# A change to a kernel

A Trainium2 kernel in Tile. Each change is traced through the code before it is run; then its result is given, and at the end why.

## The inputs

From the reference program:

~~~python
D_MODEL = 2048
BATCH = 1
SEQ = 256
DEPTH = 2
CHUNK = 64
N_MEM = 256
N_BRANCH = 4
BRANCH_WIDTH = D_MODEL // 4
HEAD_DIM = 128
N_HEADS = BRANCH_WIDTH // HEAD_DIM
IDX_HEADS = 8
IDX_DIM = 64
TOPK_MAX = 256
Q_BLOCK = 128
ROPE_BASE = 10000.0
EPS = 1e-6
W = BRANCH_WIDTH
SPLIT_SIZES = (W, W, W, W, IDX_HEADS * IDX_DIM, IDX_DIM, IDX_HEADS,
               W, W, W, W,
               W, W, W, W,
               W, W,
               N_BRANCH * D_MODEL)
IN_WIDTH = sum(SPLIT_SIZES)
DEPTH_2 = 1
MLA_HEADS = 8
Q_LORA = 512
KV_LORA = 512
QK_NOPE = 128
QK_ROPE = 64
V_DIM = 128
ROPE_THETA = 10000.0
DIL_HEADS = 8
DIL_DIM = 128
DIL_PATTERNS = ((128, 1), (512, 4), (2048, 16))
DIL_BLOCK = 64
N_BRANCH_2 = 2
D_FF = -(-8 * D_MODEL // (3 * 256)) * 256
RMS_EPS = 1e-6
NEG_INF = -1e30
D_IN = Q_LORA + KV_LORA + QK_ROPE + 3 * DIL_HEADS * DIL_DIM + N_BRANCH_2 * D_MODEL
_drawn_inputs = setup_inputs
def setup_inputs(seed=0):
    out = dict(first_inputs(seed))
    for name, value in second_inputs(seed + 1).items():
        if name != "x":
            out[name + "_2"] = value
    return out
def setup_inputs(seed=0):
    import zlib
    import numpy as np
    out = dict(_drawn_inputs(seed))
    spreads = {}
    factors = {'qk_norm_g': 8.0,
     'ret_norm_g': 4.703,
     'hgrn_norm_g': 5.03,
     'g_mix_2': 4.705,
     'b_gate_2': 8.0,
     'g_cq_2': 8.0,
     'g_ckv_2': 8.0,
     'g_q_nope_2': 8.0,
     'g_q_rope_2': 8.0,
     'g_k_nope_2': 8.0,
     'g_k_rope_2': 8.0,
     'g_q_dil_2': 8.0,
     'g_k_dil_2': 8.0,
     'g_ffn_2': 8.0}
    for name, (base, spread) in spreads.items():
        noise = np.random.default_rng([zlib.crc32(name.encode()), seed]).standard_normal(out[name].shape)
        drawn = base * np.exp(spread * noise) if base else spread * noise
        out[name] = jnp.asarray(drawn.astype(out[name].dtype))
    for name, factor in factors.items():
        out[name] = (out[name] * factor).astype(out[name].dtype)
    return out
~~~

## The kernel

This version passes the check below. Parts that the changes do not touch are left out, as marked.

~~~python
from contextlib import ExitStack
import numpy as np
import concourse.bass as bass
import concourse.tile as tile
from concourse import mybir
from concourse._compat import with_exitstack
F32 = mybir.dt.float32
F32R = mybir.dt.float32r
U8 = mybir.dt.uint8
AF = mybir.ActivationFunctionType
ALU = mybir.AluOpType
# ... lines 12 to 17 stand in the diff
DFF = 5632
EPS = 1e-6
NEG = -3.0e38
MASKED = -1.0e30
_COLS = {}
_n = 0
# ... lines 24 to 31 stand in the diff
NCOLS = _n
C_ID, C_ONE, C_END0 = 0, 128, 256
# ... lines 34 to 40 stand in the diff
    pe, dve, act, pool = nc.tensor, nc.vector, nc.scalar, nc.gpsimd
    def opn(stack, name, bufs=1, **kw):
        return stack.enter_context(tc.tile_pool(name=name, bufs=bufs, **kw))
    cp = opn(ctx, "cp")
    wp = opn(ctx, "wp")
    pm = opn(ctx, "pm", space=PSUM)
    pa = opn(ctx, "pa", space=PSUM)
    ah = cp.tile([P, KT, T], F32R, name="ah")
    al = cp.tile([P, KT, T], F32R, name="al")
    col = cp.tile([P, NCOLS], F32, name="col")
    cst = cp.tile([P, C_END0], F32, name="cst")
    rs = cp.tile([P, T], F32, name="rs")
    rc = cp.tile([P, 2], F32, name="rc")
    ssum = cp.tile([P, 2, T], F32, name="ssum")
    eps = cp.tile([P, 2], F32, name="eps")
    ident = cst[:, C_ID:C_ID + P]
    ones = cst[:, C_ONE:C_ONE + P]
    def cs(name, i=0):
        o, _ = _COLS[name]
        return col[:, o + i:o + i + 1]
    pool.dma_start(col, cols)
    pool.dma_start(cst, const1[:, :C_END0])
# ... lines 63 to 71 stand in the diff
        state["i"] += 1
        w = staged(wall[i, :, s * 1024:(s + 1) * 1024])
        for j in range(2):
            h = wp.tile([P, 512], F32R, name="wh", tag="wh", bufs=5)
            l = wp.tile([P, 512], F32R, name="wl", tag="wl", bufs=5)
            part = w[:, j * 512:(j + 1) * 512]
            with tc.high_priority():
                act.copy(h, part)
                dve.tensor_sub(l, part, h.bitcast(F32))
            yield h, l
# ... lines 82 to 94 left out
    def ntile(o, sh, sl, kt=KT, k0=0):
        for k in range(kt):
            h, l = units.get()
            mm3(o, h, l, sh[:, k0 + k], sl[:, k0 + k], k == 0, k == kt - 1)
    def stream_pair(sh, sl, kt=KT, n=2):
        ps = pm.tile([P, 2, T], F32, name="ps", tag="ps", bufs=4)
# ... lines 101 to 118 stand in the diff
    def bc(ap, n):
        return ap.unsqueeze(1).to_broadcast([P, n, T])
    def take_x(x, k0, g):
        for i in range(2):
            k = k0 + i
            act.activation(ah[:, k], x[:, i], AF.Identity, scale=cs(g, k))
            dve.scalar_tensor_tensor(al[:, k], x[:, i], cs(g, k), ah[:, k].bitcast(F32), ALU.mult, ALU.subtract)
    def add_sq(tp, x, k0):
        sq = tp.tile([P, 2, T], F32, name="xsq", tag="sh", bufs=2)
        act.activation(sq, x, AF.Square)
        if k0 == 0:
            pool.tensor_copy(ssum, sq)
        else:
            pool.tensor_tensor(ssum, ssum, sq, ALU.add)
    def x_scales():
        o = abank()
        for i in range(2):
# ... lines 136 to 167 stand in the diff
        s = tp.tile([P, 2, T], F32, name="zsig", tag="sh", bufs=3)
        act.activation(s, z, AF.Sigmoid)
        pool.tensor_tensor(z, z, s, ALU.mult)
        return z
    def split_to(h, l, src):
        act.copy(h, src)
        dve.tensor_sub(l, src, h.bitcast(F32))
    def flat(ap):
        return ap.rearrange("p a t -> p (a t)")
    def transposes(tp, p0, p1, a, full):
        o = abank([P, 4, P])
        pe.transpose(o[:, 0], p0[:, a, 0:P], ident)
        pe.transpose(o[:, 1], p1[:, a, 0:P], ident)
        n = 2
        if full:
            pe.transpose(o[:, 2], p0[:, a, P:2 * P], ident)
            n = 3
        pe.transpose(o[:, n], p1[:, a, P:2 * P], ident)
        n += 1
        pt = tp.tile([P, 4, P], F32, name="pt", tag="A", bufs=3)
        act.copy(pt[:, :n], o[:, :n])
        return pt
    def values(o, v0, v1, pt, full):
        pe.matmul(o, v0, pt[:, 0:2].rearrange("p a t -> p (a t)"), start=True, stop=False)
        if full:
# ... lines 193 to 214 stand in the diff
        return p
    b1 = ExitStack()
    c1 = opn(b1, "c1")
# ... lines 218 to 226 left out
    mk = c1.tile([P, 4, T], F32, name="mk")
    mv = c1.tile([P, 2, 512], F32, name="mv")
# ... lines 229 to 238 left out
    act.activation(lbw[:, 1:3], lbw[:, 1:3], AF.Exp)
    dve.tensor_tensor(lbw[:, 0], lbw[:, 1], lbw[:, 2], ALU.add)
    dve.reciprocal(lbw[:, 0], lbw[:, 0])
    dve.tensor_tensor(lbw[:, 1], lbw[:, 1], lbw[:, 0], ALU.mult)
    dve.tensor_tensor(lbw[:, 2], lbw[:, 2], lbw[:, 0], ALU.mult)
    dve.tensor_tensor(lbw[:, 2], lbw[:, 1], lbw[:, 2], ALU.add)
    dve.tensor_tensor(lbw[:, 4], lbw[:, 1], lbw[:, 1], ALU.subtract)
    dve.tensor_tensor(lbw[:, 5], lbw[:, 2], lbw[:, 1], ALU.subtract)
    dve.tensor_scalar(lbw[:, 6:8], lbw[:, 4:6], -1.0, 1.0, ALU.mult, ALU.add)
# ... lines 248 to 270 stand in the diff
        C = tp.tile([P, 2, T], F32, name="C", tag="kp", bufs=2)
        dve.tensor_tensor(C, ps, bc(rs, 2), ALU.mult)
        act.activation(C, C, AF.Sigmoid)
        for a in range(2):
            dve.tensor_scalar(C[:, a], C[:, a], lbw[:, 6 + l, hd + a:hd + a + 1], lbw[:, 4 + l, hd + a:hd + a + 1],
                              ALU.mult, ALU.add)
        kR = tp.tile([P, 4, T], F32, name="kR", tag="kq", bufs=3)
        kk, R = kR[:, 0:2], kR[:, 2:4]
        dve.tensor_scalar(kk, C, -1.0, 1.0, ALU.mult, ALU.add)
        pool.memset(R, 1.0)
        ps = stream_pair(ah, al)
# ... lines 282 to 284 left out
        A = tp.tile([P, 2, 3, P], F32, name="A", tag="A", bufs=3)
        o = abank([P, 2, 2, P])
        for a in range(2):
            for i in range(2):
                tt = slice(i * P, (i + 1) * P)
# ... lines 290 to 294 left out
        while half <= 128:
# ... lines 296 to 301 left out
            if half < 128:
# ... lines 303 to 307 left out
                for a in range(2):
                    for i in range(2):
                        tt = slice(i * P, (i + 1) * P)
                        pe.matmul(o[:, a, i], Tt[:, a, tt], Tt[:, a, tt], start=True, stop=True)
                for a in range(2):
                    dve.copy_predicated(A[:, a, 0:3:2], lm[:, lev].unsqueeze(1).to_broadcast([P, 2, P]), o[:, a])
            else:
                o = abank([P, 2, 2, P])
                for a in range(2):
                    pe.matmul(o[:, a, 0], Tt[:, a, 0:P], Tt[:, a, P:T], start=True, stop=True)
# ... lines 318 to 335 stand in the diff
        return v
    def retention(tp, l, p, v, br):
        hd = 2 * p
        kq = tp.tile([P, 4, T], F32, name="kq", tag="kq", bufs=3)
        for i in range(2):
            ps = stream_pair(ah, al)
            dve.tensor_tensor(kq[:, 2 * i:2 * i + 2], ps, bc(rs, 2), ALU.mult)
        sw = tp.tile([P, 4, T], F32, name="sw", tag="kq", bufs=3)
        pool.dma_start(sw[0:64], kq[64:128])
        pool.dma_start(sw[64:128], kq[0:64])
        pool.tensor_tensor(sw, sw, bc(sinT, 4), ALU.mult)
# ... lines 347 to 353 stand in the diff
            pe.matmul(o[:, 2], kq[:, a, P:T], kq[:, 2 + a, P:T], start=True, stop=True)
# ... lines 355 to 362 stand in the diff
        dve.tensor_tensor(kw, ps[:, 0], rs, ALU.mult)
        dve.tensor_copy(ki_t[0:64], kw[0:64])
        pool.dma_start(ki_b[64:128], kw[0:64])
        o = abank([P, 4, P])
        wi = tp.tile([P, 2, 8], F32, name="wi", tag="wi")
        for th in range(2):
            pe.transpose(o[:, th], kw[:, th * P:(th + 1) * P], ident)
# ... lines 370 to 375 left out
        for th in range(2):
            n = P * (th + 1)
            per = 512 // n
            sc = tp.tile([P, n], F32, name=f"sc{th}", tag=f"sc{th}")
            for h0 in range(0, 8, per):
# ... lines 381 to 386 left out
                for i in range(per):
# ... lines 388 to 390 left out
                    else:
                        dve.scalar_tensor_tensor(sc, rel[:, i], wi[:, th, h:h + 1], sc, ALU.mult, ALU.add)
            dve.memset(sc[0:64, n - 64:n], NEG)
            wk = tp.tile([P, n], F32, name=f"wk{th}", tag=f"wk{th}")
            for r in range(8):
                m8 = tp.tile([P, 8], F32, name="m8", tag="m8", bufs=2)
                src = sc if r == 0 else wk
                dve.max(m8, src)
                dve.match_replace(wk, m8, src, NEG)
            dve.tensor_tensor(wk, wk, sc, ALU.is_equal)
# ... lines 401 to 417 stand in the diff
            n = P * (th + 1)
            o = abank([P, 2, n])
            for a in range(2):
# ... lines 421 to 454 stand in the diff
        per = 16 // kt
        for j0 in range(0, KT, per):
            gts = []
            for j in range(j0, j0 + per, 2):
                ps = stream_pair(ah, al)
                g = lp.tile([P, 2, T], F32, name="gate", tag="gate", bufs=3)
                dve.tensor_tensor(g, ps, bc(rs, 2), ALU.mult)
                if bias0 is None:
# ... lines 463 to 491 left out
        tp = opn(s0, "x0")
# ... lines 493 to 499 left out
    for l in range(2):
# ... lines 501 to 505 left out
        with ExitStack() as ts:
# ... lines 507 to 516 left out
            br_a = branch_tiles("a")
            bias = index_bias(tp)
# ... lines 519 to 530 stand in the diff
            mg = [tp.tile([P, KT, T], F32R, name=f"mg{s}") for s in "hl"]
            gated(lp, br_m, 4, acc, False, fin=mg)
# ... lines 533 to 537 left out
    with ExitStack() as ls:
        lp = opn(ls, "lq")
        big = lp.tile([P, KT, T], F32, name="big")
        oa = [lp.tile([P, 8, T], F32R, name=f"oa{s}") for s in "hl"]
        ob = [lp.tile([P, 8, T], F32R, name=f"ob{s}") for s in "hl"]
        kn = big[:, 0:8]
        va = big[:, 8:16].rearrange("p (s a) t -> p s (a t)", s=2)
        with ExitStack() as ts:
# ... lines 546 to 553 stand in the diff
                for p in range(2):
                    ps = stream_pair(ah, al)
                    c = tp.tile([P, 2, T], F32, name="lat", tag="kp2", bufs=2)
                    dve.tensor_tensor(c, ps, bc(rs, 2), ALU.mult)
                    for a in range(2):
                        k = o0 + 2 * p + a
                        act.activation(ob[0][:, k], c[:, a], AF.Identity, scale=cs(gname, 2 * p + a))
                        dve.scalar_tensor_tensor(ob[1][:, k], c[:, a], cs(gname, 2 * p + a),
                                                 ob[0][:, k].bitcast(F32), ALU.mult, ALU.subtract)
                    if p == 0:
                        act.activation(ss, c, AF.Square)
                    else:
                        sq = tp.tile([P, 2, T], F32, name="lsq", tag="sh", bufs=3)
# ... lines 567 to 700 stand in the diff
            mg = [tp.tile([P, KT, T], F32R, name=f"mg2{s}") for s in "hl"]
            gated(lp, ob, 8, big, False, fin=mg, bias0=16)
            project(mg, tp, "g_ffn", xs[1], xs[2])
    with ExitStack() as ls:
# ... lines 705 to 707 left out
        for j in range(nf):
            ps = stream_pair(ah, al)
# ... lines 710 to 725 left out
for _name, _w in (
    ("a_q", 512), ("a_k", 512), ("a_v", 512), ("a_z", 512), ("a_qi", 512), ("a_ki", 64), ("a_wi", 8),
    ("b_q", 512), ("b_k", 512), ("b_v", 512), ("b_z", 512), ("c_f", 512), ("c_i", 512), ("c_q", 512), ("c_z", 512),
    ("m_q", 512), ("m_z", 512), ("gates", 4 * D),
# ... lines 730 to 732 left out
def _tiles(w):
    k, n = w.shape
    a = w.reshape(k // P, P, n // P, P).transpose(2, 0, 1, 3).reshape(-1, 16, P, P)
    return a.transpose(0, 2, 1, 3).reshape(-1, P, 2048)
# ... lines 737 to 748 stand in the diff
        def sec(name, p=None):
            o = _OFF[name]
            return w[:, o:o + 512] if p is None else w[:, o + 256 * p:o + 256 * (p + 1)]
        def gate(n):
            g0 = _OFF["gates"] + n * D
            wb = i["w_branch"][l, n]
            for j in range(0, KT, 4):
                out.append(_tiles(w[:, g0 + j * P:g0 + (j + 4) * P]))
                out.append(_tiles(wb[:, j * P:(j + 4) * P]))
        out.append(_wide(sec("c_i")))
        for p in range(2):
            out.extend(_tiles(sec(n, p)) for n in ("c_f", "c_q", "c_z"))
        out.append(_wide(sec("b_v")))
        for p in range(2):
            out.extend(_tiles(sec(n, p)) for n in ("b_k", "b_q", "b_z"))
        gate(2)
        kw = np.zeros((D, P), w.dtype)
# ... lines 766 to 777 stand in the diff
            mem(1)
        out.append(_tiles(i["w_out"][l]))
    w = i["w_in_2"][0]
    out.append(_tiles(w[:, 512:1024]))
# ... lines 782 to 798 stand in the diff
            out.append(_tiles(w[:, g0 + j * P:g0 + (j + 2) * P]))
            out.append(_tiles(wo[:, j * P:(j + 2) * P]))
    out.append(_tiles(i["w_o_2"][0]))
    gu = i["w_gate_up_2"][0].reshape(D, 2, DFF // P, P).transpose(0, 2, 1, 3).reshape(D, 2 * DFF)
    out.append(_tiles(gu))
    out.append(_tiles(i["w_down_2"][0]))
    return np.concatenate(out, 0)
def _columns(i):
    c = np.zeros((P, NCOLS), np.float32)
    def put(name, a):
        o, w = _COLS[name]
        c[:, o:o + w] = a
    for l in range(2):
        put(f"norm_g{l}", i["norm_g"][l].reshape(KT, P).T)
        put(f"qk_g{l}", i["qk_norm_g"][l].T)
        put(f"ret_g{l}", i["ret_norm_g"][l].T)
        put(f"hgrn_g{l}", i["hgrn_norm_g"][l].T)
        put(f"lb{l}", i["lb_logits"][l].T)
    put("g_mix", i["g_mix_2"][0].reshape(KT, P).T)
    put("g_ffn", i["g_ffn_2"][0].reshape(KT, P).T)
    put("b_gate", i["b_gate_2"][0].reshape(32, P).T)
    put("g_cq", i["g_cq_2"][0].reshape(4, P).T)
    put("g_ckv", i["g_ckv_2"][0].reshape(4, P).T)
# ... lines 822 to 828 stand in the diff
    ang = (np.arange(T, dtype=np.float32)[:, None] * inv[None, :]).astype(np.float64)
    c, s = np.cos(ang).T, np.sin(ang).T
    return np.concatenate([c, c], 0), np.concatenate([-s, s], 0)
def _constants():
    c1 = np.zeros((P, C_END1), np.float32)
    c1[:, C_ID:C_ID + P] = np.eye(P)
    c1[:, C_ONE:C_ONE + P] = 1.0
    cos, sin = _rope(128)
    c1[:, C_COS:C_COS + T] = cos
    c1[:, C_SIN:C_SIN + T] = sin
    t = np.arange(T)
    seen = (t[:, None] // 64) <= (t[None, :] // 64)
    for h in range(4):
        g = np.log1p(-(2.0 ** (-5.0 - h)))
        m = np.where(seen, np.exp(g * np.abs(t[:, None] - t[None, :])), 0.0) * 128.0 ** -0.5
        o = C_RET + h * 384
# ... lines 845 to 856 stand in the diff
        h = 1 << i
        lm[:, i] = (s // (2 * h) == u // (2 * h)) & (s % (2 * h) < h) & (u % (2 * h) >= h)
    d = np.abs(t[:, None] - t[None, :])
    cnt = (d <= 64).astype(np.float64)
    for dil in (4, 16):
        cnt += (d % dil == 0) & (d // dil <= 64)
    lc = np.where(cnt > 0, np.log(np.maximum(cnt, 1.0)), 0.0)
    b = np.stack([np.where(cnt > 0, lc - 2.0 ** -(h + 1.0) * d, MASKED) for h in range(8)])
    b = b.reshape(4, 2, 2, P, T).transpose(3, 0, 2, 1, 4).astype(np.float32)
    return c1, c2, lm, np.ascontiguousarray(b)
def kernel(**inputs):
# ... lines 868 to 870 left out
    c1, c2, lm, db = _constants()
# ... lines 872 to 885 left out
        nc.dram_tensor(n, a.shape, mybir.dt.from_np(a.dtype), kind="ExternalInput").ap() for n, a in arrays.items()
# ... lines 887 to 893 left out
~~~

## The check

Each version is built for the chip and then run in the instruction-level simulator with its race detector on. The run must end, and the outputs must be finite and agree with the reference within bounds. A version can fail by a data race, a semaphore race, a deadlock, NaN or inf, wrong values, a read of memory that it has not written, or a refusal by the build. The simulator fills memory that was never written with NaN and refuses most reads of bytes that still belong to an earlier tile. Tile gives a tile its slot at its first write; tiles of one tag take their slots in the order in which the code first writes them, while other ready work may be reordered; a deadlock over slots is found when the kernel is built.

## Change 1, to the kernel above

~~~diff
--- before.py
+++ after.py
@@ -12,6 +12,7 @@
 AX = mybir.AxisListType
 PSUM = bass.MemoryType.PSUM
 P = 128
+HS = 128.0 ** -0.5
 T = 256
 D = 2048
 KT = D // P
@@ -24,8 +25,8 @@
 for _name, _w in (
     ("norm_g0", 16), ("norm_g1", 16), ("qk_g0", 4), ("qk_g1", 4), ("ret_g0", 4), ("ret_g1", 4),
     ("hgrn_g0", 4), ("hgrn_g1", 4), ("lb0", 4), ("lb1", 4), ("g_mix", 16), ("b_gate", 32),
-    ("g_cq", 4), ("g_ckv", 4), ("g_qn", 1), ("g_kn", 1), ("g_qr", 1), ("g_kr", 1), ("g_qd", 1),
-    ("g_kd", 1), ("g_ffn", 16),
+    ("g_cq", 4), ("g_ckv", 4), ("g_qn", 1), ("g_kn", 1), ("g_qr", 64), ("g_kr", 64),
+    ("g_qd", 1), ("g_kd", 1), ("g_ffn", 16),
 ):
     _COLS[_name] = (_n, _w)
     _n += _w
@@ -34,7 +35,7 @@
 C_COS, C_SIN = 256, 512
 C_RET = 768
 C_END1 = C_RET + 4 * 384
-C2_COS, C2_SIN, C2_M64, C2_SWAP, C_END2 = 0, 256, 512, 640, 768
+C2_COS, C2_SIN, C_END2 = 0, 128, 256
 @with_exitstack
 def hybrid_kernel(ctx, tc, xt, memt, wall, cols, const1, const2, lmask, dilb, out):
     nc = tc.nc
@@ -63,9 +64,9 @@
     pool.memset(eps[:, 0:1], EPS)
     pool.memset(eps[:, 1:2], EPS * 128.0)
     state = {"i": 0}
-    def staged(src):
+    def staged(src, n=1024):
         w = wp.tile([P, 1024], F32, name="w", tag="w", bufs=5)
-        nc.sync.dma_start(w, src)
+        nc.sync.dma_start(w[:, :n], src)
         return w
     def parts():
         i, s = divmod(state["i"], 2)
@@ -101,18 +102,20 @@
         for i in range(n):
             ntile(ps[:, i], sh, sl, kt)
         return ps
-    def stream_v(sh, sl, kt=KT):
-        pss = [pm.tile([P, 512], F32, name="ps", tag="ps", bufs=4) for _ in range(2)]
+    def wide(sh, sl, kt=KT, n=1):
+        pss = [[pm.tile([P, 512], F32, name="ps", tag="ps", bufs=4) for _ in range(2)] for _ in range(n)]
         assert not units.left
-        k = 0
-        for _ in range(kt // 2):
-            for hh, ll in parts():
+        left = []
+        for k in range(kt):
+            for g in range(n):
+                if not left:
+                    left = list(parts())
+                hh, ll = left.pop(0)
                 for th in range(2):
                     tt = slice(th * P, (th + 1) * P)
-                    pe.matmul(pss[th], sh[:, k, tt], hh, start=k == 0, stop=False)
-                    pe.matmul(pss[th], sh[:, k, tt], ll, start=False, stop=False)
-                    pe.matmul(pss[th], sl[:, k, tt], hh, start=False, stop=k == kt - 1)
-                k += 1
+                    pe.matmul(pss[g][th], sh[:, k, tt], hh, start=k == 0, stop=False)
+                    pe.matmul(pss[g][th], sh[:, k, tt], ll, start=False, stop=False)
+                    pe.matmul(pss[g][th], sl[:, k, tt], hh, start=False, stop=k == kt - 1)
         return pss
     def abank(shape=None):
         return pa.tile(shape or [P, 2, T], F32, name="pa", tag="pa", bufs=4)
@@ -136,32 +139,42 @@
             pe.matmul(o[:, 0], ones, ssum[:, i], start=i == 0, stop=i == 1)
         act.activation(rs, o[:, 0], AF.Sqrt, scale=1.0 / D, bias=eps[:, 0:1])
         dve.reciprocal(rs, rs)
+        token_scale(rc, ssum, D)
+    def token_scale(dst, ss, n):
         q = abank([P, 4, P])
         for th in range(2):
             for i in range(2):
-                pe.matmul(q[:, th], ssum[:, i, th * P:(th + 1) * P], ones, start=i == 0, stop=i == 1)
-        act.activation(rc, q[:, 0:2, 0], AF.Sqrt, scale=1.0 / D, bias=eps[:, 0:1])
-        dve.reciprocal(rc, rc)
-    def row_scale(tp, src, name):
-        sq = tp.tile([P, 2, T], F32, name="sq_" + name, tag="sh", bufs=3)
-        act.activation(sq, src, AF.Square)
+                pe.matmul(q[:, th], ss[:, i, th * P:(th + 1) * P], ones, start=i == 0, stop=i == 1)
+        act.activation(dst, q[:, 0:2, 0], AF.Sqrt, scale=1.0 / n, bias=eps[:, 0:1])
+        dve.reciprocal(dst, dst)
+    def token_norm(tp, pss, nh, hd, name, scale=None):
+        ss = tp.tile([P, 2, nh], F32, name="ss_" + name, tag="ss", bufs=3)
+        for th in range(2):
+            sq = tp.tile([P, nh, hd], F32, name="sq_" + name, tag="sh", bufs=3)
+            src = pss[th].rearrange("p (h d) -> p h d", h=nh)
+            if scale is None:
+                act.activation(sq, src, AF.Square)
+            else:
+                act.activation(sq, src, AF.Square, scale=scale[:, th:th + 1])
+            dve.tensor_reduce(ss[:, th], sq, AX.X, ALU.add)
+        act.activation(ss, ss, AF.Sqrt, scale=1.0 / hd, bias=eps[:, 0:1])
+        dve.reciprocal(ss, ss)
+        ns = []
+        for th in range(2):
+            if scale is not None:
+                dve.tensor_scalar(ss[:, th], ss[:, th], scale[:, th:th + 1], None, ALU.mult)
+            n = tp.tile([P, nh, hd], F32, name="n_" + name, tag="vn", bufs=3)
+            src = pss[th].rearrange("p (h d) -> p h d", h=nh)
+            dve.tensor_tensor(n, src, ss[:, th].unsqueeze(2).to_broadcast([P, nh, hd]), ALU.mult)
+            ns.append(n)
+        return ns
+    def turned(ns, c0):
         o = abank()
-        pe.matmul(o.rearrange("p a t -> p (a t)"), ones, sq.rearrange("p a t -> p (a t)"), start=True, stop=True)
-        r = tp.tile([P, 2, T], F32, name="r_" + name, tag="rstd", bufs=2)
-        act.activation(r, o, AF.Sqrt, scale=1.0 / 128, bias=eps[:, 0:1])
-        dve.reciprocal(r, r)
-        return r
-    def col_scale(tp, src, name):
-        sq = tp.tile([P, 2, T], F32, name="sq_" + name, tag="sh", bufs=3)
-        act.activation(sq, src, AF.Square)
-        o = abank([P, 4, P])
         for a in range(2):
             for th in range(2):
-                pe.matmul(o[:, 2 * a + th], sq[:, a, th * P:(th + 1) * P], ones, start=True, stop=True)
-        r = tp.tile([P, 4], F32, name="c_" + name, tag="cscale", bufs=2)
-        act.activation(r, o[:, :, 0], AF.Sqrt, bias=eps[:, 1:2])
-        dve.reciprocal(r, r)
-        return r
+                src = ns[th].rearrange("p h d -> p (h d)")[:, c0 + a * P:c0 + (a + 1) * P]
+                pe.transpose(o[:, a, th * P:(th + 1) * P], src, ident)
+        return o
     def silu_z(tp, ps):
         z = tp.tile([P, 2, T], F32, name="z", tag="z", bufs=2)
         dve.tensor_tensor(z, ps, bc(rs, 2), ALU.mult)
@@ -193,22 +206,15 @@
             pe.matmul(o, v1, pt[:, 2:4].rearrange("p a t -> p (a t)"), start=False, stop=True)
         else:
             pe.matmul(o[:, P:2 * P], v1, pt[:, 2], start=False, stop=True)
-    def softmax_rows(tp, lg, n, name, scale=None, cst_scale=None):
+    def softmax_rows(tp, lg, n, name, cst_scale=None):
         nm = tp.tile([P, 2], F32, name="nm", tag="nm", bufs=4)
         su = tp.tile([P, 2], F32, name="su", tag="su", bufs=4)
         dve.tensor_reduce(nm, lg, AX.X, ALU.max, negate=True)
         p = tp.tile([P, 2, n], F32, name="p_" + name, tag="prob", bufs=3)
-        if scale is not None:
-            dve.tensor_tensor(nm, nm, scale, ALU.mult)
-        elif cst_scale is not None:
+        if cst_scale is not None:
             dve.tensor_scalar(nm, nm, cst_scale, None, ALU.mult)
         for a in range(2):
-            sc = 1.0
-            if scale is not None:
-                sc = scale[:, a:a + 1]
-            elif cst_scale is not None:
-                sc = cst_scale
-            act.activation(p[:, a], lg[:, a], AF.Exp, bias=nm[:, a:a + 1], scale=sc, accum_out=su[:, a:a + 1])
+            act.activation(p[:, a], lg[:, a], AF.Exp, bias=nm[:, a:a + 1], scale=cst_scale or 1.0, accum_out=su[:, a:a + 1])
         dve.reciprocal(su, su)
         for a in range(2):
             dve.tensor_scalar(p[:, a], p[:, a], su[:, a:a + 1], None, ALU.mult)
@@ -248,23 +254,23 @@
     def mem_kv(l, stack):
         with ExitStack() as ms:
             tp = opn(ms, f"mem{l}")
-            for c in range(4):
-                w = staged(memt[:, c * 4:(c + 1) * 4].rearrange("p k t -> p (k t)"))
-                for k in range(0, 4, 2):
-                    src = w[:, k * T:(k + 2) * T].rearrange("p (k t) -> p k t", t=T)
-                    act.copy(ah[:, c * 4 + k:c * 4 + k + 2], src)
-                    dve.tensor_sub(al[:, c * 4 + k:c * 4 + k + 2], src, ah[:, c * 4 + k:c * 4 + k + 2].bitcast(F32))
+            def take(c, n):
+                w = staged(memt[:, c:c + n].rearrange("p k t -> p (k t)"), n * T)
+                src = w[:, :n * T].rearrange("p (k t) -> p k t", t=T)
+                act.copy(ah[:, c:c + n], src)
+                dve.tensor_sub(al[:, c:c + n], src, ah[:, c:c + n].bitcast(F32))
+            c = 0
+            for n in (1, 1, 2, 2, 2, 2, 2, 2, 2):
+                take(c, n)
+                c += n
             gg = tp.tile([P, 1], F32, name="gg")
             dve.tensor_tensor(gg, cs(f"qk_g{l}", 2), cs(f"qk_g{l}", 3), ALU.mult)
+            ks, vs = wide(ah, al, n=2)
+            for th in range(2):
+                act.copy(mv[:, th], vs[th])
+            ns = token_norm(tp, ks, 4, P, "mk")
             for p in range(2):
-                ps = stream_pair(ah, al)
-                raw = tp.tile([P, 2, T], F32, name="mraw", tag="mraw", bufs=2)
-                act.copy(raw, ps)
-                r = row_scale(tp, raw, "mk")
-                dve.scalar_tensor_tensor(flat(mk[:, 2 * p:2 * p + 2]), flat(raw), gg, flat(r), ALU.mult, ALU.mult)
-            pss = stream_v(ah, al)
-            for th in range(2):
-                act.copy(mv[:, th], pss[th])
+                act.activation(mk[:, 2 * p:2 * p + 2], turned(ns, 2 * p * P), AF.Identity, scale=gg)
     def hgrn(tp, l, p, v, br):
         hd = 2 * p
         ps = stream_pair(ah, al)
@@ -318,18 +324,29 @@
                 act.copy(A[:, :, 1], o[:, :, 0])
             half *= 2
             lev += 1
-        y = abank()
-        for a in range(2):
-            values(y[:, a], v[:, 0, (hd + a) * P:(hd + a + 1) * P], v[:, 1, (hd + a) * P:(hd + a + 1) * P], A[:, a], False)
-        normed_branch(tp, y, [cs(f"hgrn_g{l}", hd + a) for a in range(2)], z, br, p)
-    def normed_branch(tp, y, g, z, br, p):
-        r = row_scale(tp, y, "y")
-        for a in range(2):
-            dve.scalar_tensor_tensor(r[:, a], y[:, a], g[a], r[:, a], ALU.mult, ALU.mult)
-        dve.tensor_tensor(r, r, z, ALU.mult)
+        normed_branch(tp, v, [A[:, 0], A[:, 1]], hd, [cs(f"hgrn_g{l}", hd + a) for a in range(2)], z, br, p)
+    def normed_branch(tp, v, ws, hd, g, z, br, p):
+        y = abank([P, 4, P])
+        for a in range(2):
+            v0, v1 = (v[:, i, (hd + a) * P:(hd + a + 1) * P] for i in range(2))
+            pe.matmul(y[:, a], ws[a][:, 0], v0, start=True, stop=True)
+            pe.matmul(y[:, 2 + a], ws[a][:, 1], v0, start=True, stop=False)
+            pe.matmul(y[:, 2 + a], ws[a][:, 2], v1, start=False, stop=True)
+        sq = tp.tile([P, 4, P], F32, name="sq_y", tag="sh", bufs=3)
+        ss = tp.tile([P, 4], F32, name="ss_y", tag="ss", bufs=3)
+        act.activation(sq, y, AF.Square)
+        dve.tensor_reduce(ss, sq, AX.X, ALU.add)
+        act.activation(ss, ss, AF.Sqrt, scale=1.0 / P, bias=eps[:, 0:1])
+        dve.reciprocal(ss, ss)
+        n = tp.tile([P, 4, P], F32, name="n_y", tag="vn", bufs=3)
+        dve.tensor_tensor(n, y, ss.unsqueeze(2).to_broadcast([P, 4, P]), ALU.mult)
+        o = turned([n[:, 0:2], n[:, 2:4]], 0)
+        r = tp.tile([P, 2, T], F32, name="yz", tag="yz", bufs=2)
+        for a in range(2):
+            dve.scalar_tensor_tensor(r[:, a], o[:, a], g[a], z[:, a], ALU.mult, ALU.mult)
         split_to(br[0][:, 2 * p:2 * p + 2], br[1][:, 2 * p:2 * p + 2], r)
     def v_tile(tp, name):
-        pss = stream_v(ah, al)
+        pss, = wide(ah, al)
         v = tp.tile([P, 2, 512], F32, name=name, tag="v", bufs=2)
         for th in range(2):
             act.activation(v[:, th], pss[th], AF.Identity, scale=rc[:, th:th + 1])
@@ -347,7 +364,7 @@
         dve.tensor_tensor(kq, kq, bc(cosT, 4), ALU.mult)
         dve.tensor_tensor(kq, kq, sw, ALU.add)
         z = silu_z(tp, stream_pair(ah, al))
-        y = abank()
+        ws = []
         for a in range(2):
             o = abank([P, 4, P])
             pe.matmul(o[:, 0:2].rearrange("p a t -> p (a t)"), kq[:, a, 0:P], kq[:, 2 + a], start=True, stop=True)
@@ -355,8 +372,8 @@
             S = tp.tile([P, 3, P], F32, name="S", tag="A", bufs=3)
             dve.tensor_tensor(S.rearrange("p a t -> p (a t)"), o[:, 0:3].rearrange("p a t -> p (a t)"),
                               retM[:, hd + a], ALU.mult)
-            values(y[:, a], v[:, 0, (hd + a) * P:(hd + a + 1) * P], v[:, 1, (hd + a) * P:(hd + a + 1) * P], S, False)
-        normed_branch(tp, y, [cs(f"ret_g{l}", hd + a) for a in range(2)], z, br, p)
+            ws.append(S)
+        normed_branch(tp, v, ws, hd, [cs(f"ret_g{l}", hd + a) for a in range(2)], z, br, p)
     def index_bias(tp):
         ps = stream_pair(ah, al, n=1)
         kw = tp.tile([P, T], F32, name="kw", tag="kw")
@@ -401,17 +418,16 @@
             dve.tensor_scalar(wk, wk, MASKED, None, ALU.mult)
             biases.append(wk)
         return biases
-    def sparse(tp, l, p, v, bias, gg, br):
+    def normed_pairs(tp, name, tag, g=None):
+        ns = token_norm(tp, wide(ah, al)[0], 4, P, name, rc)
+        outs = []
+        for p in range(2):
+            t = tp.tile([P, 2, T], F32, name=name, tag=tag, bufs=2)
+            act.activation(t, turned(ns, 2 * p * P), AF.Identity, scale=1.0 if g is None else g)
+            outs.append(t)
+        return outs
+    def sparse(tp, l, p, v, bias, kp, q, br):
         hd = 2 * p
-        ps = stream_pair(ah, al)
-        kp = tp.tile([P, 2, T], F32, name="ak", tag="kp", bufs=2)
-        dve.tensor_tensor(kp, ps, bc(rs, 2), ALU.mult)
-        r = row_scale(tp, kp, "ak")
-        dve.scalar_tensor_tensor(flat(kp), flat(kp), gg, flat(r), ALU.mult, ALU.mult)
-        ps = stream_pair(ah, al)
-        q = tp.tile([P, 2, T], F32, name="aq", tag="qp", bufs=2)
-        dve.tensor_tensor(q, ps, bc(rs, 2), ALU.mult)
-        c = col_scale(tp, q, "aq")
         z = silu_z(tp, stream_pair(ah, al))
         probs = []
         for th in range(2):
@@ -421,34 +437,29 @@
                 pe.matmul(o[:, a], q[:, a, th * P:(th + 1) * P], kp[:, a, 0:n], start=True, stop=True)
             lg = tp.tile([P, 2, n], F32, name=f"lg{th}", tag="prob", bufs=3)
             for a in range(2):
-                dve.scalar_tensor_tensor(lg[:, a], o[:, a], c[:, 2 * a + th:2 * a + th + 1], bias[th], ALU.mult, ALU.add)
+                dve.scalar_tensor_tensor(lg[:, a], o[:, a], HS, bias[th], ALU.mult, ALU.add)
             probs.append(softmax_rows(tp, lg, n, f"a{th}"))
         y = abank()
         for a in range(2):
             pt = transposes(tp, probs[0], probs[1], a, False)
             values(y[:, a], v[:, 0, (hd + a) * P:(hd + a + 1) * P], v[:, 1, (hd + a) * P:(hd + a + 1) * P], pt, False)
-        yz = tp.tile([P, 2, T], F32, name="yz", tag="rstd", bufs=2)
+        yz = tp.tile([P, 2, T], F32, name="yz", tag="yz", bufs=2)
         dve.tensor_tensor(yz, y, z, ALU.mult)
         split_to(br[0][:, 2 * p:2 * p + 2], br[1][:, 2 * p:2 * p + 2], yz)
-    def memory(tp, l, p, br):
+    def memory(tp, l, p, q, br):
         hd = 2 * p
         z = silu_z(tp, stream_pair(ah, al))
-        ps = stream_pair(ah, al)
-        q = tp.tile([P, 2, T], F32, name="mq", tag="qp", bufs=2)
-        dve.tensor_tensor(q, ps, bc(rs, 2), ALU.mult)
-        c = col_scale(tp, q, "mq")
-        cv = c.rearrange("p (a th) -> p th a", th=2)
         probs = []
         for th in range(2):
             o = abank()
             for a in range(2):
                 pe.matmul(o[:, a], q[:, a, th * P:(th + 1) * P], mk[:, hd + a], start=True, stop=True)
-            probs.append(softmax_rows(tp, o, T, f"m{th}", scale=cv[:, th]))
+            probs.append(softmax_rows(tp, o, T, f"m{th}", cst_scale=HS))
         y = abank()
         for a in range(2):
             pt = transposes(tp, probs[0], probs[1], a, True)
             values(y[:, a], mv[:, 0, (hd + a) * P:(hd + a + 1) * P], mv[:, 1, (hd + a) * P:(hd + a + 1) * P], pt, True)
-        yz = tp.tile([P, 2, T], F32, name="yz", tag="rstd", bufs=2)
+        yz = tp.tile([P, 2, T], F32, name="yz", tag="yz", bufs=2)
         dve.tensor_tensor(yz, y, z, ALU.mult)
         split_to(br[0][:, 2 * p:2 * p + 2], br[1][:, 2 * p:2 * p + 2], yz)
     def gated(lp, br, kt, acc, first, fin=None, bias0=None):
@@ -519,12 +530,15 @@
             v = v_tile(tp, "av")
             gg = tp.tile([P, 1], F32, name="gga")
             dve.tensor_tensor(gg, cs(f"qk_g{l}", 0), cs(f"qk_g{l}", 1), ALU.mult)
+            ks = normed_pairs(tp, "ak", "kp", gg)
+            qs = normed_pairs(tp, "aq", "qp")
             for p in range(2):
-                sparse(tp, l, p, v, bias, gg, br_a)
+                sparse(tp, l, p, v, bias, ks[p], qs[p], br_a)
             gated(lp, br_b, 4, acc, False)
             br_m = branch_tiles("m")
+            qs = normed_pairs(tp, "mq", "qp")
             for p in range(2):
-                memory(tp, l, p, br_m)
+                memory(tp, l, p, qs[p], br_m)
             gated(lp, br_a, 4, acc, False)
         with ExitStack() as ts:
             tp = opn(ts, f"u{l}")
@@ -546,8 +560,8 @@
             tp = opn(ts, "t2")
             tab2 = tp.tile([P, C_END2], F32, name="tab2")
             pool.dma_start(tab2, const2)
-            cos2, sin2 = tab2[:, 0:T], tab2[:, T:2 * T]
-            mean64, swap = tab2[:, C2_M64:C2_M64 + P], tab2[:, C2_SWAP:C2_SWAP + P]
+            cos2 = tab2[:, 0:128].rearrange("p (th d) -> p th d", th=2)
+            sin2 = tab2[:, 128:256].rearrange("p (th d) -> p th d", th=2)
             MS = (128.0 + 64.0) ** -0.5
             def latent(o0, gname):
                 ss = tp.tile([P, 2, T], F32, name="lss", tag="lss", bufs=2)
@@ -567,134 +581,110 @@
                         act.activation(sq, c, AF.Square)
                         pool.tensor_tensor(ss, ss, sq, ALU.add)
                 return ss
-            def latent_row(ss):
-                o = abank()
-                for i in range(2):
-                    pe.matmul(o[:, 0], ones, ss[:, i], start=i == 0, stop=i == 1)
-                r = tp.tile([P, T], F32, name="lr", tag="lr", bufs=2)
-                act.activation(r, o[:, 0], AF.Sqrt, scale=1.0 / 512, bias=eps[:, 0:1])
-                dve.reciprocal(r, r)
-                return r
-            def rope2(dst, src):
-                o = abank()
-                pe.matmul(o[:, 0], swap, src, start=True, stop=True)
-                t = tp.tile([P, T], F32, name="rp", tag="rp", bufs=2)
-                dve.tensor_tensor(t, o[:, 0], sin2, ALU.mult)
-                pool.tensor_tensor(dst, src, cos2, ALU.mult)
-                dve.tensor_tensor(dst, dst, t, ALU.add)
+            def rope2(ns, nh, g, name):
+                outs = []
+                gv = col[:, _COLS[g][0]:_COLS[g][0] + 64].unsqueeze(1).to_broadcast([P, nh, 64])
+                for th, x in enumerate(ns):
+                    dve.tensor_tensor(x, x, gv, ALU.mult)
+                    o = tp.tile([P, nh, 64], F32, name="ro_" + name, tag="vn", bufs=3)
+                    for i in range(2):
+                        h0, h1 = slice(32 * i, 32 * i + 32), slice(32 - 32 * i, 64 - 32 * i)
+                        sv = sin2[:, th, h0].unsqueeze(1).to_broadcast([P, nh, 32])
+                        dve.tensor_tensor(o[:, :, h0], x[:, :, h1], sv, ALU.mult)
+                    dve.tensor_tensor(x, x, cos2[:, th].unsqueeze(1).to_broadcast([P, nh, 64]), ALU.mult)
+                    dve.tensor_tensor(o, o, x, ALU.add)
+                    outs.append(o)
+                return outs
             skv = latent(0, "g_ckv")
-            rkv = latent_row(skv)
-            q = abank([P, 4, P])
-            for th in range(2):
-                for i in range(2):
-                    pe.matmul(q[:, th], skv[:, i, th * P:(th + 1) * P], ones, start=i == 0, stop=i == 1)
             rkc = tp.tile([P, 2], F32, name="rkc")
-            act.activation(rkc, q[:, 0:2, 0], AF.Sqrt, scale=1.0 / 512, bias=eps[:, 0:1])
-            dve.reciprocal(rkc, rkc)
+            token_scale(rkc, skv, 512)
             ps = stream_pair(ah, al, n=1)
             kr = tp.tile([P, T], F32, name="kr")
             dve.tensor_tensor(kr, ps[:, 0], rs, ALU.mult)
-            sq = tp.tile([P, T], F32, name="krsq", tag="rq", bufs=2)
-            act.activation(sq, kr, AF.Square)
+            o = abank([P, 4, P])
+            for th in range(2):
+                pe.transpose(o[:, th], kr[:, th * P:(th + 1) * P], ident)
+            kr2 = rope2(token_norm(tp, [o[:, 0], o[:, 1]], 2, 64, "kr"), 2, "g_kr", "kr")
             o = abank()
-            pe.matmul(o[:, 0], mean64, sq, start=True, stop=True)
-            r = tp.tile([P, T], F32, name="krr", tag="rr", bufs=2)
-            act.activation(r, o[:, 0], AF.Sqrt, bias=eps[:, 0:1])
-            dve.reciprocal(r, r)
-            dve.scalar_tensor_tensor(kr, kr, cs("g_kr"), r, ALU.mult, ALU.mult)
-            krr = tp.tile([P, T], F32, name="krrot")
-            rope2(krr, kr)
+            for th in range(2):
+                pe.transpose(o[:, 0, th * P:(th + 1) * P], kr2[th].rearrange("p h d -> p (h d)"), ident)
             kr_h = tp.tile([P, 2, T], F32, name="kr_h")
             pool.memset(kr_h, 0.0)
-            pool.tensor_copy(kr_h[0:64, 0], krr[0:64])
-            pool.tensor_copy(kr_h[64:128, 1], krr[64:128])
+            dve.tensor_copy(kr_h[0:64, 0], o[0:64, 0])
+            dve.tensor_copy(kr_h[64:128, 1], o[64:128, 0])
             scq = latent(4, "g_cq")
-            rq = latent_row(scq)
+            rqc = tp.tile([P, 2], F32, name="rqc")
+            token_scale(rqc, scq, 512)
             gn = tp.tile([P, 2], F32, name="gn")
             dve.tensor_tensor(gn[:, 0:1], cs("g_qn"), cs("g_kn"), ALU.mult)
             dve.tensor_tensor(gn[:, 1:2], cs("g_qd"), cs("g_kd"), ALU.mult)
-            for p in range(4):
-                ps = stream_pair(ob[0], ob[1], 4)
-                k = kn[:, 2 * p:2 * p + 2]
-                dve.tensor_tensor(k, ps, bc(rkv, 2), ALU.mult)
-                r = row_scale(tp, k, "kn")
-                dve.scalar_tensor_tensor(flat(k), flat(k), gn[:, 0:1], flat(r), ALU.mult, ALU.mult)
+            for g in range(2):
+                ns = token_norm(tp, wide(ob[0], ob[1], 4)[0], 4, P, "kn", rkc)
+                for p in range(2):
+                    act.activation(kn[:, 4 * g + 2 * p:4 * g + 2 * p + 2], turned(ns, 2 * p * P), AF.Identity, scale=gn[:, 0:1])
             for hf in range(2):
-                pss = stream_v(ob[0], ob[1], 4)
+                pss, = wide(ob[0], ob[1], 4)
                 for th in range(2):
                     act.activation(va[:, th, hf * 512:(hf + 1) * 512], pss[th], AF.Identity, scale=rkc[:, th:th + 1])
             cqh, cql = ob[0][:, 4:8], ob[1][:, 4:8]
-            for p in range(4):
-                ps = stream_pair(cqh, cql, 4)
-                qn = tp.tile([P, 2, T], F32, name="qn", tag="qn", bufs=2)
-                dve.tensor_tensor(qn, ps, bc(rq, 2), ALU.mult)
-                r = row_scale(tp, qn, "qn")
-                dve.tensor_tensor(qn, qn, r, ALU.mult)
-                ps = stream_pair(cqh, cql, 4, n=1)
-                qr = tp.tile([P, T], F32, name="qr", tag="qr", bufs=2)
-                dve.tensor_tensor(qr, ps[:, 0], rq, ALU.mult)
-                sq = tp.tile([P, T], F32, name="qrsq", tag="rq", bufs=2)
-                act.activation(sq, qr, AF.Square)
-                o = abank()
-                pe.matmul(o[:, 0], mean64, sq, start=True, stop=True)
-                r = tp.tile([P, T], F32, name="qrr", tag="rr", bufs=2)
-                act.activation(r, o[:, 0], AF.Sqrt, bias=eps[:, 0:1])
-                dve.reciprocal(r, r)
-                dve.scalar_tensor_tensor(qr, qr, cs("g_qr"), r, ALU.mult, ALU.mult)
-                qrr = tp.tile([P, T], F32, name="qrrot", tag="qrrot", bufs=2)
-                rope2(qrr, qr)
-                probs = []
-                for th in range(2):
-                    tt = slice(th * P, (th + 1) * P)
-                    o = abank()
+            ns = rope2(token_norm(tp, wide(cqh, cql, 4)[0], 8, 64, "qr", rqc), 8, "g_qr", "qr")
+            qr = tp.tile([P, 4, T], F32, name="qr")
+            for g in range(2):
+                act.copy(qr[:, 2 * g:2 * g + 2], turned(ns, 2 * g * P))
+            for g in range(2):
+                ns = token_norm(tp, wide(cqh, cql, 4)[0], 4, P, "qn", rqc)
+                for p in range(2 * g, 2 * g + 2):
+                    qn = tp.tile([P, 2, T], F32, name="qn", tag="qn", bufs=2)
+                    act.copy(qn, turned(ns, 2 * (p - 2 * g) * P))
+                    probs = []
+                    for th in range(2):
+                        tt = slice(th * P, (th + 1) * P)
+                        o = abank()
+                        for a in range(2):
+                            pe.matmul(o[:, a], qn[:, a, tt], kn[:, 2 * p + a], start=True, stop=False)
+                            pe.matmul(o[:, a], qr[:, p, tt], kr_h[:, a], start=False, stop=True)
+                        probs.append(softmax_rows(tp, o, T, f"l{th}", cst_scale=MS))
+                    y = abank()
                     for a in range(2):
-                        pe.matmul(o[:, a], qn[:, a, tt], kn[:, 2 * p + a], start=True, stop=False)
-                        pe.matmul(o[:, a], qrr[:, tt], kr_h[:, a], start=False, stop=True)
-                    probs.append(softmax_rows(tp, o, T, f"l{th}", cst_scale=MS))
-                y = abank()
-                for a in range(2):
-                    hd = 2 * p + a
-                    pt = transposes(tp, probs[0], probs[1], a, True)
-                    values(y[:, a], va[:, 0, hd * P:(hd + 1) * P], va[:, 1, hd * P:(hd + 1) * P], pt, True)
-                yz = tp.tile([P, 2, T], F32, name="yz2", tag="rstd", bufs=2)
-                act.copy(yz, y)
-                split_to(oa[0][:, 2 * p:2 * p + 2], oa[1][:, 2 * p:2 * p + 2], yz)
+                        hd = 2 * p + a
+                        pt = transposes(tp, probs[0], probs[1], a, True)
+                        values(y[:, a], va[:, 0, hd * P:(hd + 1) * P], va[:, 1, hd * P:(hd + 1) * P], pt, True)
+                    yz = tp.tile([P, 2, T], F32, name="yz2", tag="yz", bufs=2)
+                    act.copy(yz, y)
+                    split_to(oa[0][:, 2 * p:2 * p + 2], oa[1][:, 2 * p:2 * p + 2], yz)
             kd = tp.tile([P, 8, T], F32, name="kd")
             vd = tp.tile([P, 2, 1024], F32, name="vd")
-            for p in range(4):
-                ps = stream_pair(ah, al)
-                k = kd[:, 2 * p:2 * p + 2]
-                dve.tensor_tensor(k, ps, bc(rs, 2), ALU.mult)
-                r = row_scale(tp, k, "kd")
-                dve.scalar_tensor_tensor(flat(k), flat(k), gn[:, 1:2], flat(r), ALU.mult, ALU.mult)
+            for g in range(2):
+                ns = token_norm(tp, wide(ah, al)[0], 4, P, "kd", rc)
+                for p in range(2):
+                    act.activation(kd[:, 4 * g + 2 * p:4 * g + 2 * p + 2], turned(ns, 2 * p * P), AF.Identity, scale=gn[:, 1:2])
             for hf in range(2):
-                pss = stream_v(ah, al)
+                pss, = wide(ah, al)
                 for th in range(2):
                     act.activation(vd[:, th, hf * 512:(hf + 1) * 512], pss[th], AF.Identity, scale=rc[:, th:th + 1])
-            for p in range(4):
-                ps = stream_pair(ah, al)
-                q = tp.tile([P, 2, T], F32, name="dq", tag="qn", bufs=2)
-                dve.tensor_tensor(q, ps, bc(rs, 2), ALU.mult)
-                c = col_scale(tp, q, "dq")
-                probs = []
-                for th in range(2):
-                    bt = tp.tile([P, 2, T], F32, name="bt", tag="bt", bufs=3)
-                    nc.sync.dma_start(bt, dilb[:, p, th])
-                    o = abank()
-                    lg = tp.tile([P, 2, T], F32, name="dlg", tag="prob", bufs=3)
+            for g in range(2):
+                ns = token_norm(tp, wide(ah, al)[0], 4, P, "dq", rc)
+                for p in range(2 * g, 2 * g + 2):
+                    q = tp.tile([P, 2, T], F32, name="dq", tag="qn", bufs=2)
+                    act.copy(q, turned(ns, 2 * (p - 2 * g) * P))
+                    probs = []
+                    for th in range(2):
+                        bt = tp.tile([P, 2, T], F32, name="bt", tag="bt", bufs=3)
+                        nc.sync.dma_start(bt, dilb[:, p, th])
+                        o = abank()
+                        lg = tp.tile([P, 2, T], F32, name="dlg", tag="prob", bufs=3)
+                        for a in range(2):
+                            pe.matmul(o[:, a], q[:, a, th * P:(th + 1) * P], kd[:, 2 * p + a], start=True, stop=True)
+                        dve.scalar_tensor_tensor(flat(lg), flat(o), HS, flat(bt), ALU.mult, ALU.add)
+                        probs.append(softmax_rows(tp, lg, T, f"d{th}"))
+                    y = abank()
                     for a in range(2):
-                        pe.matmul(o[:, a], q[:, a, th * P:(th + 1) * P], kd[:, 2 * p + a], start=True, stop=True)
-                    for a in range(2):
-                        dve.scalar_tensor_tensor(lg[:, a], o[:, a], c[:, 2 * a + th:2 * a + th + 1], bt[:, a], ALU.mult, ALU.add)
-                    probs.append(softmax_rows(tp, lg, T, f"d{th}"))
-                y = abank()
-                for a in range(2):
-                    hd = 2 * p + a
-                    pt = transposes(tp, probs[0], probs[1], a, True)
-                    values(y[:, a], vd[:, 0, hd * P:(hd + 1) * P], vd[:, 1, hd * P:(hd + 1) * P], pt, True)
-                yz = tp.tile([P, 2, T], F32, name="yz3", tag="rstd", bufs=2)
-                act.copy(yz, y)
-                split_to(ob[0][:, 2 * p:2 * p + 2], ob[1][:, 2 * p:2 * p + 2], yz)
+                        hd = 2 * p + a
+                        pt = transposes(tp, probs[0], probs[1], a, True)
+                        values(y[:, a], vd[:, 0, hd * P:(hd + 1) * P], vd[:, 1, hd * P:(hd + 1) * P], pt, True)
+                    yz = tp.tile([P, 2, T], F32, name="yz3", tag="yz", bufs=2)
+                    act.copy(yz, y)
+                    split_to(ob[0][:, 2 * p:2 * p + 2], ob[1][:, 2 * p:2 * p + 2], yz)
             gated(lp, oa, 8, big, True, bias0=0)
         with ExitStack() as ts:
             tp = opn(ts, "u2")
@@ -737,12 +727,13 @@
 def _wide(w):
     k = w.shape[0]
     return w.reshape(k // 512, 4, P, 512).transpose(0, 2, 1, 3).reshape(-1, P, 2048)
+def _wide2(w):
+    return w.reshape(-1, 2, P, 1024).transpose(0, 2, 1, 3).reshape(-1, P, 2048)
 def _pieces(i):
     out = []
     def mem(l):
         w = i["w_mem_kv"][l]
-        out.append(_tiles(w[:, :512]))
-        out.append(_wide(w[:, 512:]))
+        out.append(_wide2(w))
     mem(0)
     for l in range(2):
         w = i["w_in"][l]
@@ -766,12 +757,11 @@
         kw[:, :72] = w[:, _OFF["a_ki"]:_OFF["a_ki"] + 72]
         out.append(_tiles(kw))
         out.append(_tiles(sec("a_qi")))
-        out.append(_wide(sec("a_v")))
-        for p in range(2):
-            out.extend(_tiles(sec(n, p)) for n in ("a_k", "a_q", "a_z"))
+        out.extend(_wide(sec(n)) for n in ("a_v", "a_k", "a_q"))
+        out.append(_tiles(sec("a_z")))
         gate(1)
-        for p in range(2):
-            out.extend(_tiles(sec(n, p)) for n in ("m_z", "m_q"))
+        out.append(_wide(sec("m_q")))
+        out.append(_tiles(sec("m_z")))
         gate(0)
         gate(3)
         if l == 0:
@@ -782,17 +772,12 @@
     out.append(_tiles(np.concatenate([w[:, 1024:1088], w[:, 1024:1088]], 1)))
     out.append(_tiles(w[:, 0:512]))
     kv = i["w_ukv_2"][0].reshape(512, 8, 256)
-    out.append(_tiles(kv[:, :, :128].reshape(512, 1024)))
-    vv = kv[:, :, 128:].reshape(512, 1024)
-    out.append(_wide(vv[:, :512]))
-    out.append(_wide(vv[:, 512:]))
-    uq = i["w_uq_2"][0].reshape(512, 4, 2, 192)
-    uq = np.concatenate([uq[..., :128].reshape(512, 4, 256), uq[..., 128:].reshape(512, 4, 128)], 2)
-    out.append(_tiles(uq.reshape(512, 1536)))
-    out.append(_tiles(w[:, 2112:3136]))
-    out.append(_wide(w[:, 3136:3648]))
-    out.append(_wide(w[:, 3648:4160]))
-    out.append(_tiles(w[:, 1088:2112]))
+    uq = i["w_uq_2"][0].reshape(512, 8, 192)
+    for a in (kv[..., :128], kv[..., 128:], uq[..., 128:], uq[..., :128]):
+        a = a.reshape(512, -1)
+        out.extend(_wide(a[:, c:c + 512]) for c in range(0, a.shape[1], 512))
+    for o in (2112, 2624, 3136, 3648, 1088, 1600):
+        out.append(_wide(w[:, o:o + 512]))
     for n, wo in ((0, i["w_o_mla_2"][0]), (1, i["w_o_dil_2"][0])):
         g0 = 4160 + n * D
         for j in range(0, KT, 2):
@@ -822,7 +807,7 @@
     for name, src in (("g_qn", "g_q_nope_2"), ("g_kn", "g_k_nope_2"), ("g_qd", "g_q_dil_2"), ("g_kd", "g_k_dil_2")):
         put(name, i[src][0][:, None])
     for name, src in (("g_qr", "g_q_rope_2"), ("g_kr", "g_k_rope_2")):
-        put(name, np.tile(i[src][0], 2)[:, None])
+        put(name, np.broadcast_to(i[src][0], (P, 64)))
     return c
 def _rope(dim):
     inv = np.float32(10000.0) ** (-np.arange(0, dim, 2, dtype=np.float32) / np.float32(dim))
@@ -845,12 +830,7 @@
         c1[:, o:o + 256] = m[:P]
         c1[:, o + 256:o + 384] = m[P:, P:]
     cos, sin = _rope(64)
-    c2 = np.zeros((P, C_END2), np.float32)
-    c2[:, :T] = np.concatenate([cos, cos], 0)
-    c2[:, T:2 * T] = np.concatenate([sin, sin], 0)
-    c2[:, C2_M64:C2_M64 + P] = np.kron(np.eye(2), np.ones((64, 64))) / 64
-    f = np.arange(P)
-    c2[f ^ 32, C2_SWAP + f] = 1.0
+    c2 = np.concatenate([a.T.reshape(2, P, 64).transpose(1, 0, 2).reshape(P, 128) for a in (cos, sin)], 1).astype(np.float32)
     lm = np.zeros((P, 7, P), np.float32)
     s, u = np.arange(P)[:, None], np.arange(P)[None, :]
     for i in range(7):
~~~

### Trace

1. Hunks in order.
 - `HS`; `g_qr`/`g_kr` grow to 64 columns in `col`; const2 shrinks to 256 columns.
 - `staged` gets a width. `stream_v` becomes `wide`, using tag `ps`.
 - `token_scale`, `token_norm` and `turned` replace `row_scale` and `col_scale` (new tags `ss`, `vn`).
 - `softmax_rows` loses `scale`. `mem_kv` is rebuilt. `normed_branch` now forms y itself.
 - `retention` collects `ws`. `normed_pairs` feeds `sparse` and `memory`. `rstd` is renamed `yz`.
 - The MLA and dilated parts go token-major; host packing and constants follow.

2. Do host pieces match the stream? For mem, `_wide2` turns [2048,1024] into 8 pieces of [128, 2·1024]. Half s of piece j is k = 2j+s: 512 K columns, then 512 V columns. `wide(ah, al, n=2)` at k=0 refills `left` with two parts, gives g=0 the K half and g=1 the V half; k=7 takes half 7; k=15 takes half 15. There are 32 pulls, so `left` ends empty. With n=1, kt=16, one half serves two k and `_wide` packs two k per half. With kt=4, two halves make exactly one piece, so `divmod(state["i"], 2)` stays aligned.

3. Branch order. The code takes `v_tile`, `ak`, `aq`, then z for p=0,1; the host emits `("a_v", "a_k", "a_q")`, then `_tiles(sec("a_z"))`. `_tiles` is column-tile major, so p=0 takes tiles 0,1 and p=1 tiles 2,3. `gate(1)` follows for `br_b`, then m_q and m_z, then `gate(0)`. The MLA order is kn (2 pieces), va (2), qr (1), qn (2); the host loops `kv[..., :128], kv[..., 128:], uq[..., 128:], uq[..., :128]` with sizes 1024, 1024, 512, 1024. Then 2112, 2624 (kd), 3136, 3648 (vd), 1088, 1600 (dq). All agree.

4. PSUM. `wide(n=2)` takes all four `ps` slots, first written in list order. `act.copy(mv[:, th], vs[th])` releases two; the K pair is released by the products in `token_norm`, which need no TensorE work in between. So a following stream that waits on `ps` cannot block its own release. The `left` list holds two `wh` and two `wl` tiles against five slots. Each accumulator in `wide` has its own bank, so interleaved groups do not clear each other.

5. Can a start flag spoil y in `normed_branch`? y is one bank: `y[:, a]` is complete in one matmul, then `y[:, 2 + a]` starts and its second matmul follows at once. The next start, for a=1, comes after that sum is finished; the Trainium skill's PSUM page says a first matmul clears written bits over the bank, not the data. Nothing partial is open then. In `token_scale` th=0 is likewise complete before th=1 starts.

6. Is the y mathematics the same? Old `values` used v0 as stationary against weight blocks (s0,t0),(s0,t1), and v1 against (s1,t1). Now the weights are stationary: block 0 gives tokens 0–127, blocks 1 and 2 give tokens 128–255. y is (t0,a0),(t0,a1),(t1,a0),(t1,a1). `turned([n[:, 0:2], n[:, 2:4]], 0)` transposes column block a of token half th to `o[:, a, th*P...]`, as z expects. The final operation has one PSUM input and one SBUF input.

7. Norm scaling. `Square` with `scale=rc` gives rc²x²; the reduce over the innermost axis gives per-head sums; after sqrt and reciprocal, `ss` is multiplied by rc, so n = rc·x/rms. Old `col_scale` used no 1/128 factor and eps·128, folding in 128^-0.5; new q is unit-rms and `HS` restores that factor in sparse, memory and dilated logits. `softmax_rows` scales both the negated maximum and the exponent's input. `rkc`/`rqc` use 1/512, as before.

8. Rope. For i=0, h0=0:32, h1=32:64; for i=1, h0=32:64, h1=0:32. `_rope` returns sine as [-s, s], so out[:32] = x[:32]c − x[32:]s. The host table maps [64,256] to [P,2,64] for each of cos and sin; the kernel views columns 0:128 and 128:256 as (th,d). The gain is broadcast to all partitions by `np.broadcast_to(i[src][0], (P, 64))` into 64 columns, and read with that width.

9. Does `vn` with three slots jam in `rope2`? n0, n1 and o0 fill it. o1 needs n0, whose last reader is `dve.tensor_tensor(o, o, x, ALU.add)` for th=0, earlier in the same code. Then n1 is free, and o0, o1 end with their transposes. In the qn and dq loops ns stays live over two p, but nothing else in those loops writes `vn`. `kp` and `qp` hold exactly two tiles, which `ks` and `qs` need together; mq comes after sparse has read q. No cycle is seen.

10. Initialisation. `take` widths 1,1,2×7 sum to 16, covering `ah` and `al`; only `w[:, :n * T]` is read after the narrow DMA. `kr_h` is memset over all and then filled at 0:64 and 64:128 by VectorE from PSUM, which GpSimd could not read. The kr transpose carries two copies of the 64 dims, so both halves are filled. `qr[:, p]` holds heads 2p and 2p+1 in matching halves. All four `qr` planes are written by g=0,1.

11. Could ScalarE and VectorE collide on kr's bank, where both token halves share it? VectorE's products wait on `ss`, which depends on both squares, so the reads are ordered. Transpose sources and identity are fp32 SBUF; outputs are fp32 PSUM.

12. Operands. `HS` is an immediate in `scalar_tensor_tensor`; `scale=gg` is a [P,1] tile, which the ScalarE page allows as a per-partition scale. Reductions are fp32. `split_to` targets keep their shapes.

13. Space. The layer pool gains 6 KiB of `vn` and small `ss`, and loses `cscale`; `rstd` becomes `yz`, same size. `col` gains 504 bytes. The mem pool swaps `mraw` and `rstd` (8 KiB) for `vn` (6 KiB). t2 gains `vn` and a larger qr but drops `lr`, `rp`, `rq`, `rr`, `qrrot` and 2 KiB of table. The layer total cannot be formed because its allocations are partly left out.

14. Weighing: order, banks, slots, layouts and scalings all close. The riskiest new access is `rope2`'s fourth `vn` tile, closed by the add that ends n0. What remains is the layer pool's small growth and unseen callers. A pass is forecast.

Verdict before the run: it passes the check (chance of passing: 87 in 100).

### Result

The version passed the check.

## Why change 1 passed

A near version deadlocked:

~~~text
DeadlockException: Deadlock detected!
Tile n_aq_5458 (needed by I-5459, InstTensorTensor from kernel.py::168) is waiting for a slot of tag 'vn' of pool 't0' (bufs=3); all of that tag's slots are held by n_ak_5262, n_ak_5265, n_aq_5455.
Tile ps_7690 (needed by I-7701, InstMatmult from kernel.py::93) is waiting for a slot of tag 'ps' (without tag= or offset=, a tile's tag is its name) of pool 'pm' (bufs=4); all of that tag's slots are held by ps_5268, ps_7292, ps_7293, ps_7492.
[cut]
~~~

From that version to this one:

~~~diff
--- before.py
+++ after.py
@@ -419,10 +419,14 @@
             biases.append(wk)
         return biases
-    def sparse(tp, l, p, v, bias, ks, qs, gg, br):
+    def normed_pairs(tp, name, tag, g=None):
+        ns = token_norm(tp, wide(ah, al)[0], 4, P, name, rc)
+        outs = []
+        for p in range(2):
+            t = tp.tile([P, 2, T], F32, name=name, tag=tag, bufs=2)
+            act.activation(t, turned(ns, 2 * p * P), AF.Identity, scale=1.0 if g is None else g)
+            outs.append(t)
+        return outs
+    def sparse(tp, l, p, v, bias, kp, q, br):
         hd = 2 * p
-        kp = tp.tile([P, 2, T], F32, name="ak", tag="kp", bufs=2)
-        act.activation(kp, turned(ks, hd * P), AF.Identity, scale=gg)
-        q = tp.tile([P, 2, T], F32, name="aq", tag="qp", bufs=2)
-        act.copy(q, turned(qs, hd * P))
         z = silu_z(tp, stream_pair(ah, al))
         probs = []
@@ -443,8 +447,6 @@
         dve.tensor_tensor(yz, y, z, ALU.mult)
         split_to(br[0][:, 2 * p:2 * p + 2], br[1][:, 2 * p:2 * p + 2], yz)
-    def memory(tp, l, p, qs, br):
+    def memory(tp, l, p, q, br):
         hd = 2 * p
-        q = tp.tile([P, 2, T], F32, name="mq", tag="qp", bufs=2)
-        act.copy(q, turned(qs, hd * P))
         z = silu_z(tp, stream_pair(ah, al))
         probs = []
@@ -529,13 +531,13 @@
             gg = tp.tile([P, 1], F32, name="gga")
             dve.tensor_tensor(gg, cs(f"qk_g{l}", 0), cs(f"qk_g{l}", 1), ALU.mult)
-            ks = token_norm(tp, wide(ah, al)[0], 4, P, "ak", rc)
-            qs = token_norm(tp, wide(ah, al)[0], 4, P, "aq", rc)
+            ks = normed_pairs(tp, "ak", "kp", gg)
+            qs = normed_pairs(tp, "aq", "qp")
             for p in range(2):
-                sparse(tp, l, p, v, bias, ks, qs, gg, br_a)
+                sparse(tp, l, p, v, bias, ks[p], qs[p], br_a)
             gated(lp, br_b, 4, acc, False)
             br_m = branch_tiles("m")
-            qs = token_norm(tp, wide(ah, al)[0], 4, P, "mq", rc)
+            qs = normed_pairs(tp, "mq", "qp")
             for p in range(2):
-                memory(tp, l, p, qs, br_m)
+                memory(tp, l, p, qs[p], br_m)
             gated(lp, br_a, 4, acc, False)
         with ExitStack() as ts:
~~~

The place most likely to break was the `vn` tag: `n = tp.tile([P, nh, hd], F32, name="n_" + name, tag="vn", bufs=3)` gives each `token_norm` call two of three slots, and they stay held until their last reader, for `ak` and `aq` the last `turned(ns, ...)`, has read them.

In the near version `ks = token_norm(...)` and `qs = token_norm(...)` stood back to back in the code, while their readers sat later, inside `sparse`. Four tiles were therefore needed at once. The message shows this: `n_aq_5458` waits for a `vn` slot while `n_ak_5262`, `n_ak_5265` and `n_aq_5455` hold all three. The `n_ak` tiles could be freed only by transposes in `sparse`, which the code writes after the `aq` norm. The `ps` line is likely the consequence: an accumulator that the stuck product should read stays held.

In this version `normed_pairs` does both `act.activation(t, turned(ns, 2 * p * P), AF.Identity, ...)` before it returns. The last readers of the two `n_ak` tiles now stand in the code before the first writes of the `n_aq` tiles, so the second `n_aq` tile can wait for a slot that will be freed, and the results live on in `kp` and `qp`, each with `bufs=2` for exactly two tiles. The slot rule comes from the statement of Tile under "The check" and from the message.

On a chip. No chip run of this version is shown, and a pass in the simulator leaves that open.

The trace in hindsight. The forecast was right. Step 9 decided it, but only partly: it counted `rope2`'s four `vn` tiles and found `kp` and `qp` exactly filled, yet did not count `n_ak` and `n_aq` between the two `normed_pairs` calls, where the near version jammed.

Step 14 calls the riskiest access "`rope2`'s fourth `vn` tile"; the four `n_ak`/`n_aq` tiles carried the same risk, and the transposes inside `normed_pairs` close it.

Step 4's "need no TensorE work in between" holds for `token_norm` itself, but its `vn` writes can wait on earlier transposes; here those are written earlier.

Step 13 rightly formed no layer total, because some of its allocations are in left-out lines. The pass settles space and unseen callers for the build and simulator.

To carry over. When a helper returns tiles of a rotating tag and is called twice, count the tiles live until each one's last reader, and check that the first call's readers are written before the second call's tiles exceed `bufs`.
